# A change to a kernel

A Trainium2 kernel in Tile. Each change is traced through the code before it is run; then its result is given, and at the end why.

## The inputs

From the reference program:

~~~python
D_MODEL = 1024
BATCH = 1
SEQ = 1024
DEPTH = 2
N_MIXERS = 4
RMS_EPS = 1e-6
NEG = -1e30
D_FF = -(-(8 * D_MODEL) // (3 * 256)) * 256
HEAD_DIM = 64
ATT_HEADS = D_MODEL // HEAD_DIM
ROPE_DIM = HEAD_DIM // 4
ROPE_THETA = 500000.0
S5_GROUP = 16
S5_GROUPS = D_MODEL // S5_GROUP
S5_STATE = 64
S5_DT_MIN = 1e-3
S5_DT_MAX = 1e-1
DIL_PATTERNS = ((128, 1), (512, 4), (2048, 16))
DIL_BLOCK = 128
HGRN_HEAD_DIM = 128
HGRN_HEADS = D_MODEL // HGRN_HEAD_DIM
HGRN_CHUNK = 64
MOBA_BLOCK = 256
MOBA_TOPK = 3
MOBA_Q_CHUNK = 32
kernel_name = "hybrid_s5_dilated_hgrn2_moba_trunk"
~~~

The reference program's inputs, by name, type and shape:

~~~text
x: float32 [1, 1024, 1024]
positions: int32 [1, 1024]
norm_mix: float32 [2, 1024]
norm_ffn: float32 [2, 1024]
norm_final: float32 [1024]
s5_a_re: float32 [1, 64, 64]
s5_a_im: float32 [1, 64, 64]
s5_log_dt: float32 [1, 64]
s5_b_re: float32 [1, 64, 64, 16]
s5_b_im: float32 [1, 64, 64, 16]
s5_c_re: float32 [1, 64, 16, 64]
s5_c_im: float32 [1, 64, 16, 64]
s5_d: float32 [1, 1024]
s5_w_glu: float32 [1, 1024, 2048]
s5_b_glu: float32 [1, 2048]
dil_w_qkv: float32 [1, 1024, 3072]
dil_w_o: float32 [1, 1024, 1024]
hgrn_w_in: float32 [0, 1024, 4096]
hgrn_lower_bound: float32 [2, 1024]
hgrn_norm: float32 [0, 128]
hgrn_w_o: float32 [0, 1024, 1024]
moba_w_qkv: float32 [0, 1024, 3072]
moba_w_o: float32 [0, 1024, 1024]
ffn_w_gate_up: float32 [2, 1024, 5632]
ffn_w_down: float32 [2, 2816, 1024]
~~~

## The kernel

This version passes the check below. Parts that the changes do not touch are left out, as marked.

~~~python
import math
from contextlib import ExitStack
import numpy as np
import concourse.bass as bass
import concourse.tile as tile
from concourse import mybir
F32 = mybir.dt.float32
F32R = mybir.dt.float32r
I32 = mybir.dt.int32
AF = mybir.ActivationFunctionType
ALU = mybir.AluOpType
PSUM = bass.MemoryType.PSUM
DRAM = bass.MemoryType.DRAM
D = 1024
S = 1024
NT = 8
DFF = 2816
NF = DFF // 128
HEADS = 16
EPS = 1e-6
NEG = -1e30
MAGIC = 12582912.0
# ... lines 23 to 28 left out
PI_SAFE = 3.1415925
ROPE_THETA = 500000.0
def shape_constants():
    ident = np.eye(128, dtype=np.float32)
    i16 = np.tile(np.eye(16, dtype=np.float32), (8, 1))
    p = np.arange(128)[:, None]
    u = np.arange(1024)[None, :]
    delta = p + 896 - u
    c = ((delta >= 0) & (delta <= 128)).astype(np.float64)
# ... lines 38 to 40 left out
    inv = (np.float32(ROPE_THETA) ** (-np.arange(0, 16, 2, dtype=np.float32) / np.float32(16))).astype(np.float32)
    inv = np.broadcast_to(inv[None, :], (128, 8)).copy()
    return {"ident": ident, "i16": i16, "lc": lc, "inv": inv}
def trunk(tc, a, out, dbg=None):
    nc = tc.nc
    V, A, G, T = nc.vector, nc.scalar, nc.gpsimd, nc.tensor
    top = ExitStack()
    const = top.enter_context(tc.tile_pool(name="const", bufs=1))
    wpool = top.enter_context(tc.tile_pool(name="wpool", bufs=3))
    big = top.enter_context(tc.tile_pool(name="big", bufs=32))
    t2p = top.enter_context(tc.tile_pool(name="t2p", bufs=5))
    cnt = [0]
    def uid(s):
        cnt[0] += 1
        return f"{s}_{cnt[0]}"
    def B4(name, dt=F32, shape=(128, 1024)):
        return big.tile(list(shape), dt, tag="b4", name=uid(name))
    def T2(name, dt=F32, shape=(128, 512)):
        return t2p.tile(list(shape), dt, tag="t2", name=uid(name))
    def dump(name, ap):
        if dbg is not None and name in dbg:
            nc.sync.dma_start(dbg[name], ap)
    def copy(o, i):
        A.activation(o, i, AF.Copy)
    ident = const.tile([128, 128], F32, name="ident")
    nc.sync.dma_start(ident, a["ident"])
    vec = const.tile([128, 56], F32, name="vec")
    ones_c = const.tile([128, 1], F32, name="ones_c")
    V.memset(ones_c, 1.0 / D)
    mhalf = const.tile([128, 8], F32, name="mhalf")
    V.memset(mhalf, -0.5)
    halfpi = const.tile([128, 1], F32, name="halfpi")
    V.memset(halfpi, math.pi / 2)
    def load_w(src, g=None, view=(8, 128)):
        raw = wpool.tile([128, 1024], F32, tag="raw", name=uid("wraw"), bufs=2)
        hi = whl.tile([128, 1024], F32R, tag="whi", name=uid("whi"), bufs=3)
        lo = whl.tile([128, 1024], F32R, tag="wlo", name=uid("wlo"), bufs=3)
        for dst, s in src:
            nc.sync.dma_start(dst(raw), s)
        if g is not None:
            r3 = raw.rearrange("p (k c) -> p k c", k=view[0])
            G.tensor_tensor(r3, r3, g.unsqueeze(2).to_broadcast([128, view[0], view[1]]), op=ALU.mult)
        copy(hi, raw)
        V.tensor_sub(lo, raw, hi.bitcast(F32))
        return hi, lo
    def w_cols(w, c0):
        return [(lambda r: r.rearrange("p (k c) -> p k c", k=8),
                 w[:, c0:c0 + 128].rearrange("(k p) c -> p k c", p=128))]
    def w_rows(w, k):
        return [(lambda r: r, w[k * 128:(k + 1) * 128, :])]
    def mm3(ps, lh, ll, rh, rl, first, last):
        T.matmul(ps, lh, rh, start=first, stop=False)
        T.matmul(ps, lh, rl, start=False, stop=False)
        T.matmul(ps, ll, rh, start=False, stop=last)
    def sincos(pool, shape, theta, tag):
        n = pool.tile(shape, F32, name=tag + "_n")
        V.tensor_scalar(n, theta, 1.0 / (2 * math.pi), MAGIC, op0=ALU.mult, op1=ALU.add)
        V.tensor_scalar(n, n, MAGIC, None, op0=ALU.subtract)
# ... lines 99 to 102 left out
        co = pool.tile(shape, F32, name=tag + "_c")
        si = pool.tile(shape, F32, name=tag + "_s")
        A.activation(si, theta, AF.Sin)
        A.activation(co, n, AF.Sin, bias=halfpi, scale=-1.0)
        return co, si
    def exp_acc(pool, shape, x, tag):
        n = pool.tile(shape, F32, name=tag + "_n")
        r = pool.tile(shape, F32, name=tag + "_r")
        q = pool.tile(shape, F32, name=tag + "_q")
        e = pool.tile(shape, I32, name=tag + "_e")
        V.tensor_scalar(r, x, -87.0, 88.0, op0=ALU.max, op1=ALU.min)
        V.tensor_scalar(n, r, LOG2E, MAGIC, op0=ALU.mult, op1=ALU.add)
        V.tensor_scalar(n, n, MAGIC, None, op0=ALU.subtract)
        V.scalar_tensor_tensor(r, n, -LN2_HI, r, op0=ALU.mult, op1=ALU.add)
        V.scalar_tensor_tensor(r, n, -LN2_LO, r, op0=ALU.mult, op1=ALU.add)
        V.tensor_scalar(e, n, 127.0, 8388608.0, op0=ALU.add, op1=ALU.mult)
        V.tensor_scalar(q, r, 1.0 / 5040, None, op0=ALU.mult)
        for cst in (1.0 / 720, 1.0 / 120, 1.0 / 24, 1.0 / 6, 0.5, 1.0):
            V.scalar_tensor_tensor(q, q, cst, r, op0=ALU.add, op1=ALU.mult)
        o = pool.tile(shape, F32, name=tag + "_o")
        V.scalar_tensor_tensor(o, q, 1.0, e.bitcast(F32), op0=ALU.add, op1=ALU.mult)
        return o
    s5 = ExitStack()
    s5b = s5.enter_context(tc.tile_pool(name="s5b", bufs=6))
    def SB(name, dt=F32, shape=(128, 1024)):
        return s5b.tile(list(shape), dt, tag="s5b", name=uid(name))
    sm = s5.enter_context(tc.tile_pool(name="sm", bufs=1))
    kp = s5.enter_context(tc.tile_pool(name="kp", bufs=1))
    ptr = s5.enter_context(tc.tile_pool(name="ptr", bufs=4, space=PSUM))
    pey = s5.enter_context(tc.tile_pool(name="pey", bufs=2, space=PSUM))
    dram = s5.enter_context(tc.tile_pool(name="scr", bufs=1, space=DRAM))
    def PT(name):
        return ptr.tile([128, 512], F32, tag="ptr", name=uid(name))
    st = sm.tile([32, 2, 128], F32, name="st")
    ldt = sm.tile([32, 2], F32, name="ldt")
    ldx = sm.tile([32, 2, 64], F32, name="ldx")
    vst = sm.tile([56, 128], F32, name="vst")
# ... lines 140 to 147 left out
    i16 = sm.tile([128, 16], F32, name="i16")
    A.dma_start(i16, a["i16"])
    bt = B4("bt", shape=(128, 2, 32, 16))
    craw = B4("craw", shape=(128, 2, 4, 2, 64))
    gb = T2("gb", shape=(128, 32, 16))
    for ri, nm in ((0, "s5_b_re"), (1, "s5_b_im")):
        A.dma_start(bt[:, ri], a[nm][0].rearrange("(q e) p c -> (e p) q c", e=2))
    for e in range(2):
        gsrc = a["norm_mix"][0].rearrange("(q e c) -> e q c", e=2, c=16)[e]
        A.dma_start(gb[64 * e:64 * e + 64], gsrc.unsqueeze(0).to_broadcast([64, 32, 16]))
    for ri, nm in ((0, "s5_c_re"), (1, "s5_c_im")):
        for b in range(4):
            for e in range(2):
                cs = a[nm][0].rearrange("(b q e) c p -> b e q c p", b=4, e=2)[b, e]
                A.dma_start(craw[:, ri, b, e], cs)
    X = []
    ss = sm.tile([128, 8], F32, name="ss")
    xv = a["x"][0].rearrange("(m j) d -> j m d", j=8)
    for j in range(8):
        xj = B4(f"x{j}")
        nc.sync.dma_start(xj, xv[j])
        X.append(xj)
        junk = B4("junk")
        A.activation(junk, xj, AF.Square, accum_out=ss[:, j:j + 1])
    V.tensor_scalar(ss, ss, 1.0 / D, EPS, op0=ALU.mult, op1=ALU.add)
    rs0 = sm.tile([128, 8], F32, name="rs0")
    G.tensor_tensor(rs0, ss, mhalf, op=ALU.pow)
    V.tensor_copy(ldx, ldt.unsqueeze(2).to_broadcast([32, 2, 64]))
    pp = PT("pp")
    T.transpose(pp[:, 0:32], st[:, 0], ident[:32, :32])
    T.transpose(pp[:, 32:64], st[:, 1], ident[:32, :32])
    T.transpose(pp[:, 64:96], ldx.rearrange("q e p -> q (e p)"), ident[:32, :32])
    T.transpose(pp[:, 96:152], vst, ident[:56, :56])
    lam = sm.tile([128, 3, 32], F32, name="lam")
    V.tensor_copy(lam.rearrange("p a q -> p (a q)"), pp[:, 0:96])
    copy(vec, pp[:, 96:152])
    bglu, g_mix1, g_ffn, dsk, g_mix0 = vec[:, 0:16], vec[:, 16:24], (vec[:, 24:32], vec[:, 32:40]), vec[:, 40:48], vec[:, 48:56]
    dt_ = exp_acc(sm, [128, 32], lam[:, 2], "edt")
    xe = sm.tile([128, 2, 32], F32, name="xe")
    V.tensor_mul(xe[:, 0], lam[:, 0], dt_)
    V.tensor_scalar(xe[:, 1], xe[:, 0], 8.0, None, op0=ALU.mult)
    ang = sm.tile([128, 8, 32], F32, name="ang")
    V.tensor_mul(ang[:, 0], lam[:, 1], dt_)
    n0 = sm.tile([128, 32], F32, name="n0")
    V.tensor_scalar(n0, ang[:, 0], 1.0 / (2 * math.pi), MAGIC, op0=ALU.mult, op1=ALU.add)
    V.tensor_scalar(n0, n0, MAGIC, None, op0=ALU.subtract)
# ... lines 194 to 198 left out
    mag = exp_acc(sm, [128, 2, 32], xe, "emag")
    pw = sm.tile([128, 2, 9, 32], F32, name="pw")
# ... lines 201 to 204 left out
    fr = sm.tile([128, 2, 32], F32, name="fr")
    ft = sm.tile([128, 3, 32], F32, name="ft")
# ... lines 207 to 218 left out
    bb = B4("bb", shape=(128, 2, 32, 16))
    btm = B4("btm", shape=(128, 2, 32, 16))
    V.tensor_mul(bt, bt, gb.unsqueeze(1).to_broadcast([128, 2, 32, 16]))
    def bc16(ap):
        return ap.unsqueeze(2).to_broadcast([128, 32, 16])
# ... lines 224 to 229 left out
    pt = sm.tile([128, 2, 4, 32], F32, name="pt")
# ... lines 231 to 234 left out
        dst = pw[:, :, lo_ + 1:lo_ + 1 + n]
# ... lines 236 to 241 left out
    pwr = sm.tile([128, 2, 8, 32], F32, name="pwr")
    for j in range(8):
        G.tensor_copy(pwr[:, :, j], pw[:, :, 8 - j])
    ct = B4("ct", shape=(128, 2, 32, 16))
    for ri in range(2):
# ... lines 247 to 250 left out
    tabs = [[B4(f"tab{ri}{h}", shape=(128, 16, 64)) for h in range(2)] for ri in range(2)]
    seam = sm.tile([128, 2, 2, 32], F32, name="seam")
    for h in range(2):
        tcs, tsn = tabs[0][h], tabs[1][h]
        qs = slice(16 * h, 16 * h + 16)
# ... lines 256 to 259 left out
        for k in range(1, 6):
# ... lines 261 to 268 left out
            V.tensor_mul(t2[:, :, :n], tcs[:, :, 0:n], wi)
            G.tensor_sub(tcs[:, :, n:2 * n], tcs[:, :, n:2 * n], t1[:, :, :n])
            G.tensor_add(tsn[:, :, n:2 * n], tsn[:, :, n:2 * n], t2[:, :, :n])
    V.tensor_mul(seam[:, 0, 0], mag[:, 1], wc[:, 7])
    V.tensor_copy(seam[:, 0, 1], seam[:, 0, 0])
    V.tensor_mul(seam[:, 1, 1], mag[:, 1], ws[:, 7])
    V.tensor_scalar(seam[:, 1, 0], seam[:, 1, 1], -1.0, None, op0=ALU.mult)
    dg = sm.tile([128, 8], F32, name="dg")
    V.tensor_mul(dg, dsk, g_mix0)
    rho = [sm.tile([128, 2, 4, 64], F32, name=f"rho{i}") for i in range(2)]
    bbd = [sm.tile([128, 2, 4, 32], F32, name=f"bbd{i}") for i in range(2)]
    kbuf = [sm.tile([128, 256], F32, name=f"kbuf{i}") for i in range(2)]
    sst = [sm.tile([128, 2, 4, 129], F32, name=f"sst{i}") for i in range(2)]
    for i in range(2):
        G.memset(rho[i], 0.0)
        G.memset(bbd[i], 0.0)
        G.memset(kbuf[i], 0.0)
        G.memset(sst[i], 0.0)
    scr = dram.tile([8, 128, 256], F32, name="scr")
    xts = top.enter_context(tc.tile_pool(name="xts", bufs=1, space=DRAM)).tile([8, 128, 1024], F32, name="xts")
    ZH, ZL = [], []
    for t in range(NT):
        qs = slice(4 * t, 4 * t + 4)
        pb = t % 2
        xt = B4(f"xT{t}")
        for hf in range(2):
            p = PT("pxT")
            for jj in range(4):
                T.transpose(p[:, jj * 128:(jj + 1) * 128], X[4 * hf + jj][:, 128 * t:128 * t + 128], ident)
            copy(xt[:, 512 * hf:512 * hf + 512], p)
        nc.sync.dma_start(xts[t], xt)
        u = SB("u", shape=(128, 8, 8, 16))
        for j in range(8):
            A.activation(u[:, :, j], X[j][:, 128 * t:128 * t + 128].rearrange("m (g c) -> m g c", c=16),
                         AF.Copy, scale=rs0[:, j:j + 1])
        U = SB("U", shape=(128, 8, 128))
        for hf in range(2):
            p = PT("pU")
            for gg in range(4):
                T.transpose(p[:, gg * 128:(gg + 1) * 128], u[:, 4 * hf + gg].rearrange("m j c -> m (j c)"), ident)
            copy(U[:, 4 * hf:4 * hf + 4].rearrange("p g m -> p (g m)"), p)
        def apw(tab, ri):
            return tab[:, ri, 0:8, qs].rearrange("p d q -> p q d").unsqueeze(3).to_broadcast([128, 4, 8, 16])
        def abc(tab, ri):
            return tab[:, ri, qs].unsqueeze(2).to_broadcast([128, 4, 8, 16])
        def cprod(dst, tab, mat, nm):
            m2 = SB(nm + "m", shape=(128, 2, 4, 8, 16))
            V.tensor_mul(dst[:, 0], apw(tab, 0), abc(mat, 0))
            V.tensor_mul(m2[:, 0], apw(tab, 1), abc(mat, 1))
            V.tensor_mul(dst[:, 1], apw(tab, 0), abc(mat, 1))
            V.tensor_mul(m2[:, 1], apw(tab, 1), abc(mat, 0))
            G.tensor_sub(dst[:, 0], dst[:, 0], m2[:, 0])
            G.tensor_add(dst[:, 1], dst[:, 1], m2[:, 1])
        P = SB("P", shape=(128, 2, 4, 8, 16))
        cprod(P, pwr, bb, "P")
        P0 = SB("P0", shape=(128, 2, 4, 128))
        for ri in range(2):
            p = PT("pP")
            for q in range(4):
                T.transpose(p[:, q * 128:(q + 1) * 128], P[:, ri, q].rearrange("p j c -> p (j c)"), ident)
            copy(P0[:, ri].rearrange("p q x -> p (q x)"), p)
        E = pey.tile([128, 2, 4, 128], F32, tag="ey", name=uid("E"))
        for ri in range(2):
            for q in range(4):
                for e in range(2):
                    T.matmul(E[64 * e:64 * e + 64, ri, q], P0[:, ri, q, 64 * e:64 * e + 64], U[:, 2 * q + e],
                             start=True, stop=True)
        tcs = tabs[0][t // 4][:, 4 * (t % 4):4 * (t % 4) + 4].unsqueeze(2).to_broadcast([128, 4, 2, 64])
        tsn = tabs[1][t // 4][:, 4 * (t % 4):4 * (t % 4) + 4].unsqueeze(2).to_broadcast([128, 4, 2, 64])
        R = B4("R", shape=(128, 2, 2, 4, 64))
        R2 = B4("R2", shape=(128, 2, 2, 4, 64))
        def ev(ri):
            return E[:, ri].rearrange("p q (s m) -> p q s m", s=2)
        def rv(tl, ri):
            return tl[:, :, ri].rearrange("p s q m -> p q s m")
        V.tensor_mul(rv(R, 0), ev(0), tcs)
        V.tensor_mul(rv(R2, 0), ev(1), tsn)
        V.tensor_mul(rv(R, 1), ev(1), tcs)
        V.tensor_mul(rv(R2, 1), ev(0), tsn)
        G.tensor_add(R[:, :, 0], R[:, :, 0], R2[:, :, 0])
        G.tensor_sub(R[:, :, 1], R[:, :, 1], R2[:, :, 1])
        copy(rho[pb][:, :, :, 1:64],
             mag[:, 1, qs].unsqueeze(1).unsqueeze(3).to_broadcast([128, 2, 4, 63]))
        W = B4("W", shape=(128, 2, 2, 4, 64))
        rflat = rho[pb].rearrange("p r q m -> p (r q m)")
        V.tensor_tensor_scan(W[:, 0].rearrange("p r q m -> p (r q m)"), rflat,
                             R[:, 0].rearrange("p r q m -> p (r q m)"), 0.0, ALU.mult, ALU.add)
        sx = kp.tile([128, 2, 2, 4, 1], F32, tag="sx", name=uid("sx"), bufs=2)
        V.tensor_mul(sx[:, 0], W[:, 0, :, :, 63:64], seam[:, 0, :, qs].unsqueeze(3))
        for ri in range(2):
            V.tensor_mul(sx[:, 1, ri], W[:, 0, 1 - ri, :, 63:64], seam[:, 1, ri, qs].unsqueeze(2))
        V.tensor_add(sx[:, 0], sx[:, 0], sx[:, 1])
        V.tensor_add(R[:, 1, :, :, 0:1], R[:, 1, :, :, 0:1], sx[:, 0])
        V.tensor_tensor_scan(W[:, 1].rearrange("p r q m -> p (r q m)"), rflat,
                             R[:, 1].rearrange("p r q m -> p (r q m)"), 0.0, ALU.mult, ALU.add)
        sd = sst[pb]
        R3 = B4("R3", shape=(128, 2, 4, 2, 64))
        def wv(ri):
            return W[:, :, ri].rearrange("p s q m -> p q s m")
        def sv(ri):
            return sd[:, ri, :, 1:129].rearrange("p q (s m) -> p q s m", s=2)
        V.tensor_mul(sv(0), wv(0), tcs)
        V.tensor_mul(R3[:, 0], wv(1), tsn)
        V.tensor_mul(sv(1), wv(1), tcs)
        V.tensor_mul(R3[:, 1], wv(0), tsn)
        G.tensor_sub(sd[:, 0, :, 1:129], sd[:, 0, :, 1:129], R3[:, 0].rearrange("p q s m -> p q (s m)"))
        G.tensor_add(sd[:, 1, :, 1:129], sd[:, 1, :, 1:129], R3[:, 1].rearrange("p q s m -> p q (s m)"))
        GG = B4("GG", shape=(128, 2, 4, 8, 16))
        m2 = B4("Gm", shape=(128, 2, 4, 8, 16))
        nct = kp.tile([128, 4, 16], F32, tag="nct", name=uid("nct"), bufs=2)
        V.tensor_scalar(nct, ct[:, 1, qs], -1.0, None, op0=ALU.mult)
        ncb = nct.unsqueeze(2).to_broadcast([128, 4, 8, 16])
        V.tensor_mul(GG[:, 0], apw(pw, 0), abc(ct, 0))
        V.tensor_mul(m2[:, 0], apw(pw, 1), abc(ct, 1))
        V.tensor_mul(GG[:, 1], apw(pw, 0), ncb)
        V.tensor_mul(m2[:, 1], apw(pw, 1), abc(ct, 0))
        G.tensor_sub(GG, GG, m2)
        for e in range(2):
            copy(bbd[pb][64 * e:64 * e + 64, :, :, 16 * e:16 * e + 16], bb[64 * e:64 * e + 64, :, qs])
        pk = PT("pk")
        for q in range(4):
            for ri in range(2):
                T.matmul(pk[32 * q:32 * q + 32, 0:128], bbd[pb][:, ri, q], GG[:, ri, q].rearrange("p d c -> p (d c)"),
                         start=(ri == 0), stop=(ri == 1))
        copy(kbuf[pb][:, 128:256], pk[:, 0:128])
        V.scalar_tensor_tensor(kbuf[pb][:, 128:144], i16, dg[:, t:t + 1], kbuf[pb][:, 128:144], op0=ALU.mult, op1=ALU.add)
        nc.sync.dma_start(scr[t], kbuf[pb])
        T0 = B4("T0", shape=(128, 8, 128))
        sview = scr[t].rearrange("(g c) w -> c g w", c=16)
        for j in range(8):
            nc.sync.dma_start(T0[16 * j:16 * j + 16], sview[:, :, 128 - 16 * j:256 - 16 * j])
        Y = pey.tile([128, 2, 4, 128], F32, tag="ey", name=uid("Y"))
        for e in range(2):
            for q in range(4):
                T.matmul(Y[:, e, q], U[:, 2 * q + e], T0[:, 2 * q + e], start=True, stop=False)
                for ri in range(2):
                    T.matmul(Y[:, e, q], sd[64 * e:64 * e + 64, ri, q, 0:128],
                             GG[64 * e:64 * e + 64, ri, q].rearrange("p d c -> p (d c)"),
                             start=False, stop=(ri == 1))
        Z = B4("Z", shape=(128, 8, 4, 2, 16))
        for e in range(2):
            A.activation(Z[:, :, :, e].rearrange("m i q c -> m q i c"),
                         Y[:, e].rearrange("m q (i c) -> m q i c", c=16), AF.Gelu_apprx_tanh)
        zh, zl = B4(f"zh{t}", F32R), B4(f"zl{t}", F32R)
        for hf in range(2):
            p = PT("pZ")
            for ii in range(4):
                T.transpose(p[:, ii * 128:(ii + 1) * 128], Z[:, 4 * hf + ii].rearrange("m q e c -> m (q e c)"), ident)
            cs = slice(512 * hf, 512 * hf + 512)
            copy(zh[:, cs], p)
            V.tensor_sub(zl[:, cs], p, zh[:, cs].bitcast(F32))
        ZH.append(zh)
        ZL.append(zl)
        dump(f"z{t}", zh.bitcast(F32))
        dump(f"zl{t}", zl.bitcast(F32))
    s5.close()
    whl = top.enter_context(tc.tile_pool(name="whl", bufs=3))
    hlp = top.enter_context(tc.tile_pool(name="hlp", bufs=8))
    rpool = top.enter_context(tc.tile_pool(name="rpool", bufs=1))
    ff = ExitStack()
    pm = ff.enter_context(tc.tile_pool(name="pm", bufs=8, space=PSUM))
    def PB(name):
        return pm.tile([128, 512], F32, tag="b", name=uid(name))
    def half(ap, hf):
        return ap[:, 512 * hf:512 * hf + 512]
    HH, HL = [], []
    acc = B4("acc0")
    accv = acc.rearrange("p (m i) -> p i m", i=8)
    for m in range(NT):
        wv_ = load_w(w_cols(a["s5_w_glu"][0], 128 * m))
        wg_ = load_w(w_cols(a["s5_w_glu"][0], 1024 + 128 * m))
        ps = [[PB("glu") for _ in range(2)] for _ in range(2)]
        for k in range(NT):
            ks = slice(128 * k, 128 * k + 128)
            for hf in range(2):
                for vg, w in ((0, wv_), (1, wg_)):
                    mm3(ps[hf][vg], w[0][:, ks], w[1][:, ks], half(ZH[k], hf), half(ZL[k], hf), k == 0, k == NT - 1)
        hh = B4(f"hh{m}", F32R)
        hl = hlp.tile([128, 1024], F32R, tag="hl", name=uid("hl"))
        xt = B4("xtl")
        nc.sync.dma_start(xt, xts[m])
        for hf in range(2):
            sg = T2("sg")
            A.activation(sg, ps[hf][1], AF.Sigmoid, bias=bglu[:, 8 + m:9 + m])
            V.scalar_tensor_tensor(sg, ps[hf][0], bglu[:, m:m + 1], sg, op0=ALU.add, op1=ALU.mult)
            V.tensor_add(sg, sg, half(xt, hf))
            sg3 = sg.rearrange("p (i m) -> p i m", i=4)
            hs = slice(4 * hf, 4 * hf + 4)
            hv = hh.rearrange("p (m i) -> p i m", i=8)[:, hs]
            lv = hl.rearrange("p (m i) -> p i m", i=8)[:, hs]
            copy(hv, sg3)
            V.tensor_sub(lv, sg3, hv.bitcast(F32))
            if m == 0:
                A.activation(accv[:, hs], sg3, AF.Square)
            else:
                A.activation(sg, sg, AF.Square)
                G.tensor_add(accv[:, hs], accv[:, hs], sg3)
# ... lines 466 to 468 left out
    def rstd_compact(acc, nm):
        p = PB("st")
        for b in range(8):
            T.matmul(p[:, b:b + 1], acc[:, 128 * b:128 * b + 128], ones_c, start=True, stop=True)
        ms = rpool.tile([128, 8], F32, name=nm + "_ms")
        V.tensor_scalar(ms, p[:, 0:8], EPS, None, op0=ALU.add)
        r = rpool.tile([128, 8], F32, name=nm + "_r")
        G.tensor_tensor(r, ms, mhalf, op=ALU.pow)
        return r
    def rstd_bcast(acc, nm):
        r = rstd_compact(acc, nm)
        rb = B4(nm + "rb")
        for hf in range(2):
            p = PB("rb")
            for b in range(4):
                c = 4 * hf + b
                T.matmul(p[:, 128 * b:128 * b + 128], r[:, c:c + 1].to_broadcast([128, 128]), ident, start=True, stop=True)
            copy(half(rb, hf), p)
        return rb
    def gate_up(layer, acc):
        w = a["ffn_w_gate_up"][layer]
        g = g_ffn[layer]
        hid = []
        rb = None
        for m in range(NF):
            wg_ = load_w(w_cols(w, 128 * m), g)
            wu_ = load_w(w_cols(w, DFF + 128 * m), g)
            ps = [[PB("gu") for _ in range(2)] for _ in range(2)]
            for k in range(NT):
                ks = slice(128 * k, 128 * k + 128)
                for hf in range(2):
                    for vg, ww in ((0, wg_), (1, wu_)):
                        mm3(ps[hf][vg], ww[0][:, ks], ww[1][:, ks], half(HH[k], hf), half(HL[k], hf), k == 0, k == NT - 1)
            if rb is None:
                rb = rstd_bcast(acc, f"ffn{layer}")
            hd = B4(f"hid{layer}_{m}")
            for hf in range(2):
                s_ = T2("s_")
                V.tensor_mul(s_, ps[hf][0], half(rb, hf))
                V.tensor_mul(half(hd, hf), ps[hf][1], half(rb, hf))
                A.activation(s_, s_, AF.Silu)
                G.tensor_mul(half(hd, hf), half(hd, hf), s_)
            hid.append(hd)
        return hid
    def split_half(src, hf):
        h_, l_ = T2("sh", F32R), T2("sl", F32R)
        copy(h_, half(src, hf))
        V.tensor_sub(l_, half(src, hf), h_.bitcast(F32))
        return h_, l_
    def down_feature(src, w, acc, tag):
        nk = len(src)
        for hf in range(2):
            ps = [PB("dn") for _ in range(8)]
            for k0 in range(0, nk, 2):
                ws_ = [load_w(w_rows(w, k)) for k in (k0, k0 + 1)]
                ss_ = [split_half(src[k], hf) for k in (k0, k0 + 1)]
                for m in range(NT):
# ... lines 526 to 542 left out
    hid = gate_up(0, acc)
# ... lines 544 to 547 left out
    at = ExitStack()
    am = at.enter_context(tc.tile_pool(name="am", bufs=1))
    pqk = at.enter_context(tc.tile_pool(name="pqk", bufs=1, space=PSUM))
    psc = at.enter_context(tc.tile_pool(name="psc", bufs=2, space=PSUM))
    ptp = at.enter_context(tc.tile_pool(name="ptp", bufs=2, space=PSUM))
    pov = at.enter_context(tc.tile_pool(name="pov", bufs=1, space=PSUM))
    lc = B4("lc")
    nc.sync.dma_start(lc, a["lc"])
    posi = am.tile([128, 8], I32, name="posi")
    nc.sync.dma_start(posi, a["positions"][0].rearrange("(t p) -> p t", p=128))
    inv = am.tile([128, 8], F32, name="inv")
    nc.sync.dma_start(inv, a["inv"])
    posf = am.tile([128, 8], F32, name="posf")
    V.tensor_copy(posf, posi)
    th = am.tile([128, 8, 8], F32, name="th")
# ... lines 563 to 565 left out
    O = [None] * 8
    def w_qk(p, kq):
        ks = slice(512 * kq, 512 * kq + 512)
        r = []
        for x in range(2):
            c0 = 1024 * x + 128 * p
            r.append((lambda rw, x=x: rw.rearrange("p (k x c) -> p k x c", k=4, x=2)[:, :, x],
                      wqkv[ks, c0:c0 + 128].rearrange("(k p) c -> p k c", p=128)))
        return r
    def w_v(p, kq):
        ks = slice(512 * kq, 512 * kq + 512)
        c0 = 2048 + 128 * p
        return [(lambda rw: rw.rearrange("p (k c) -> p k c", k=4),
                 wqkv[ks, c0:c0 + 256].rearrange("(k p) c -> p k c", p=128))]
    vt = {}
    qkst = {}
    def proj256(ws_, tau):
        p = pqk.tile([128, 512], F32, tag="qk", name=uid("pqk"))
        ts_ = slice(128 * tau, 128 * tau + 128)
        for k in range(NT):
            w = ws_[k // 4]
            cs = slice(256 * (k % 4), 256 * (k % 4) + 256)
            mm3(p[:, 0:256], HH[k][:, ts_], HL[k][:, ts_], w[0][:, cs], w[1][:, cs], k == 0, k == NT - 1)
        return p
    def stage_v(p):
        ws_ = [load_w(w_v(p, kq), g_mix1[:, 4 * kq:4 * kq + 4], (4, 256)) for kq in range(2)]
        tl = [B4(f"v{p}_{i}", F32R, (128, 8, 2, 64)) for i in range(4)]
        for tau in range(8):
            ps = proj256(ws_, tau)
            for i in range(4):
                src = ps[:, 64 * i:64 * i + 64]
                A.activation(tl[i][:, tau, 0], src, AF.Copy, scale=rs1[:, tau:tau + 1])
                V.scalar_tensor_tensor(tl[i][:, tau, 1], src, rs1[:, tau:tau + 1], tl[i][:, tau, 0].bitcast(F32),
                                       op0=ALU.mult, op1=ALU.subtract)
        for i in range(4):
            vt[2 * p + i] = tl[i]
    def stage_qk(p):
        ws_ = [load_w(w_qk(p, kq), g_mix1[:, 4 * kq:4 * kq + 4], (4, 256)) for kq in range(2)]
        nat = [B4(f"nat{p}{i}", shape=(128, 4, 4, 64)) for i in range(2)]
        for tau in range(8):
# ... lines 606 to 608 left out
        for hf in range(2):
            tl = nat[hf]
            rp = T2("rp", shape=(128, 4, 4, 4, 8))
            cb = rc[:, 4 * hf:4 * hf + 4].unsqueeze(2).to_broadcast([128, 4, 4, 8])
            sb = rsn[:, 4 * hf:4 * hf + 4].unsqueeze(2).to_broadcast([128, 4, 4, 8])
            x1, x2 = tl[:, :, :, 0:8], tl[:, :, :, 8:16]
            G.tensor_mul(rp[:, 0], x1, cb)
            G.tensor_mul(rp[:, 1], x2, sb)
# ... lines 617 to 619 left out
            G.tensor_add(x2, rp[:, 2], rp[:, 3])
        Q = [B4(f"Q{p}{h}", F32R) for h in range(2)]
        KH = [B4(f"KH{p}{h}", F32R) for h in range(2)]
        KL = B4(f"KL{p}", F32R)
        for hf in range(2):
            cs = slice(512 * hf, 512 * hf + 512)
            for x in range(2):
                pt_ = ptp.tile([128, 512], F32, tag="pt", name=uid("ptqk"))
# ... lines 628 to 630 left out
                for h in range(2):
                    own = slice(64 * h, 64 * h + 64)
                    oth = slice(64 - 64 * h, 128 - 64 * h)
                    if x == 0:
                        copy(Q[h][own, cs], pt_[own])
                        V.tensor_sub(Q[h][oth, cs], pt_[own], Q[h][own, cs].bitcast(F32))
                    else:
                        copy(KH[h][own, cs], pt_[own])
                        copy(KH[h][oth, cs], pt_[own])
                if x == 1:
                    for h in range(2):
                        own = slice(64 * h, 64 * h + 64)
                        V.tensor_sub(KL[own, cs], pt_[own], KH[h][own, cs].bitcast(F32))
        qkst[p] = (Q, KH, KL)
    def stage_attn(p):
        Q, KH, KL = qkst.pop(p)
        o = B4(f"o{p}")
        O[p] = o
        for h in range(2):
            own = slice(64 * h, 64 * h + 64)
            v = vt.pop(2 * p + h)
            den = am.tile([128, 8], F32, tag="den", name=uid("den"), bufs=2)
            pos = [None] * 8
            for gq in range(4):
                for i in (2 * gq, 2 * gq + 1):
                    n = 128 * (i + 1)
                    qs = slice(128 * i, 128 * i + 128)
                    sc = psc.tile([128, 1024], F32, tag="sc", name=uid("sc"))
                    for c0 in range(0, n, 512):
                        w = min(512, n - c0)
                        T.matmul(sc[:, c0:c0 + w], Q[h][:, qs], KH[h][:, c0:c0 + w], start=True, stop=False)
                        T.matmul(sc[:, c0:c0 + w], Q[h][own, qs], KL[own, c0:c0 + w], start=False, stop=True)
                    s_ = B4("s_")
                    mx = am.tile([128, 2], F32, tag="mx", name=uid("mx"), bufs=4)
                    V.tensor_tensor_reduce(s_[:, 0:n], sc[:, 0:n], lc[:, 896 - 128 * i:1024], op0=ALU.add, op1=ALU.max,
                                           scale=1.0, scalar=-3.0e38, accum_out=mx[:, 0:1])
                    V.tensor_scalar(mx[:, 1:2], mx[:, 0:1], -0.125, None, op0=ALU.mult)
                    A.activation(s_[:, 0:n], s_[:, 0:n], AF.Exp, bias=mx[:, 1:2], scale=0.125, accum_out=den[:, i:i + 1])
                    pos[i] = s_
                po = pov.tile([128, 256], F32, tag="po", name=uid("po"))
                nj = 2 * gq + 2
                for jp in range(gq + 1):
                    pt_ = ptp.tile([128, 2, 2, 128], F32, tag="pt", name=uid("ptp"))
# ... lines 674 to 703 left out
                rd = am.tile([128, 2], F32, tag="rd", name=uid("rd"), bufs=2)
                V.reciprocal(rd, den[:, 2 * gq:2 * gq + 2])
                pr = ptp.tile([128, 512], F32, tag="pt", name=uid("prd"))
                for ii in range(2):
                    T.matmul(pr[:, 128 * ii:128 * ii + 128], rd[:, ii:ii + 1].to_broadcast([128, 128]), ident, start=True, stop=True)
                rdb = am.tile([64, 256], F32, tag="rdb", name=uid("rdb"), bufs=1)
                copy(rdb, pr[0:64, 0:256])
                ol = am.tile([64, 256], F32, tag="ol", name=uid("ol"), bufs=1)
# ... lines 712 to 722 left out
    pm = ff.enter_context(tc.tile_pool(name="pm2", bufs=8, space=PSUM))
    acc = B4("acc2")
    down_feature(O, a["dil_w_o"][0], acc, "h2")
    hid = gate_up(1, acc)
    gf = B4("gf")
    nc.sync.dma_start(gf, a["norm_final"].unsqueeze(0).to_broadcast([128, 1024]))
    identr = const.tile([128, 128], F32R, name="identr")
    copy(identr, ident)
    wd = a["ffn_w_down"][1]
    for hf in range(2):
# ... lines 733 to 742 left out
        for tt in range(4):
# ... lines 744 to 748 left out
            fs = rpool.tile([128, 4], F32, tag="fs", name=uid("fs"), bufs=2)
# ... lines 750 to 761 left out
_INS = ["x", "positions", "norm_mix", "norm_ffn", "norm_final", "s5_a_re", "s5_a_im", "s5_log_dt", "s5_b_re",
        "s5_b_im", "s5_c_re", "s5_c_im", "s5_d", "s5_w_glu", "s5_b_glu", "dil_w_qkv", "dil_w_o", "ffn_w_gate_up",
        "ffn_w_down"]
def kernel(**inputs):
# ... lines 766 to 771 left out
    for name, arr in data.items():
        arrays[f"in_{name}_dram"] = arr
        aps[name] = nc.dram_tensor(f"in_{name}_dram", arr.shape, mybir.dt.from_np(arr.dtype), kind="ExternalInput").ap()
    out = nc.dram_tensor("out_0_dram", (1, S, D), F32, kind="ExternalOutput").ap()
# ... lines 776 to 780 left out
~~~

## The check

Each version is built for the chip and then run in the instruction-level simulator with its race detector on. The run must end, and the outputs must be finite and agree with the reference within bounds. A version can fail by a data race, a semaphore race, a deadlock, NaN or inf, wrong values, a read of memory that it has not written, or a refusal by the build. The simulator fills memory that was never written with NaN and refuses most reads of bytes that still belong to an earlier tile. Tile gives a tile its slot at its first write; tiles of one tag take their slots in the order in which the code first writes them, while other ready work may be reordered; a deadlock over slots is found when the kernel is built.

## Change 1, to the kernel above

~~~diff
--- before.py
+++ after.py
@@ -47,14 +47,17 @@
     top = ExitStack()
     const = top.enter_context(tc.tile_pool(name="const", bufs=1))
     wpool = top.enter_context(tc.tile_pool(name="wpool", bufs=3))
-    big = top.enter_context(tc.tile_pool(name="big", bufs=32))
+    zpool = top.enter_context(tc.tile_pool(name="zpool", bufs=16))
     t2p = top.enter_context(tc.tile_pool(name="t2p", bufs=5))
     cnt = [0]
     def uid(s):
         cnt[0] += 1
         return f"{s}_{cnt[0]}"
+    cur = {}
     def B4(name, dt=F32, shape=(128, 1024)):
-        return big.tile(list(shape), dt, tag="b4", name=uid(name))
+        return cur["big"].tile(list(shape), dt, tag="b4", name=uid(name))
+    def Z4(name, dt=F32, shape=(128, 1024)):
+        return zpool.tile(list(shape), dt, tag="z4", name=uid(name))
     def T2(name, dt=F32, shape=(128, 512)):
         return t2p.tile(list(shape), dt, tag="t2", name=uid(name))
     def dump(name, ap):
@@ -123,9 +126,7 @@
         V.scalar_tensor_tensor(o, q, 1.0, e.bitcast(F32), op0=ALU.add, op1=ALU.mult)
         return o
     s5 = ExitStack()
-    s5b = s5.enter_context(tc.tile_pool(name="s5b", bufs=6))
-    def SB(name, dt=F32, shape=(128, 1024)):
-        return s5b.tile(list(shape), dt, tag="s5b", name=uid(name))
+    cur["big"] = s5.enter_context(tc.tile_pool(name="big5", bufs=23))
     sm = s5.enter_context(tc.tile_pool(name="sm", bufs=1))
     kp = s5.enter_context(tc.tile_pool(name="kp", bufs=1))
     ptr = s5.enter_context(tc.tile_pool(name="ptr", bufs=4, space=PSUM))
@@ -164,7 +165,7 @@
     ss = sm.tile([128, 8], F32, name="ss")
     xv = a["x"][0].rearrange("(m j) d -> j m d", j=8)
     for j in range(8):
-        xj = B4(f"x{j}")
+        xj = Z4(f"x{j}")
         nc.sync.dma_start(xj, xv[j])
         X.append(xj)
         junk = B4("junk")
@@ -287,9 +288,14 @@
     scr = dram.tile([8, 128, 256], F32, name="scr")
     xts = top.enter_context(tc.tile_pool(name="xts", bufs=1, space=DRAM)).tile([8, 128, 1024], F32, name="xts")
     ZH, ZL = [], []
-    for t in range(NT):
-        qs = slice(4 * t, 4 * t + 4)
-        pb = t % 2
+    def apw(tab, ri, qs):
+        return tab[:, ri, 0:8, qs].rearrange("p d q -> p q d").unsqueeze(3).to_broadcast([128, 4, 8, 16])
+    def abc(tab, ri, qs):
+        return tab[:, ri, qs].unsqueeze(2).to_broadcast([128, 4, 8, 16])
+    def tabq(ri, t):
+        return tabs[ri][t // 4][:, 4 * (t % 4):4 * (t % 4) + 4].unsqueeze(2).to_broadcast([128, 4, 2, 64])
+    us, Us, Ps, Gs, Ts, Es = {}, {}, {}, {}, {}, {}
+    def st_x(t):
         xt = B4(f"xT{t}")
         for hf in range(2):
             p = PT("pxT")
@@ -297,44 +303,83 @@
                 T.transpose(p[:, jj * 128:(jj + 1) * 128], X[4 * hf + jj][:, 128 * t:128 * t + 128], ident)
             copy(xt[:, 512 * hf:512 * hf + 512], p)
         nc.sync.dma_start(xts[t], xt)
-        u = SB("u", shape=(128, 8, 8, 16))
+    def st_u(t):
+        u = B4("u", shape=(128, 8, 8, 16))
         for j in range(8):
             A.activation(u[:, :, j], X[j][:, 128 * t:128 * t + 128].rearrange("m (g c) -> m g c", c=16),
                          AF.Copy, scale=rs0[:, j:j + 1])
-        U = SB("U", shape=(128, 8, 128))
+        U = B4("U", shape=(128, 8, 128))
         for hf in range(2):
             p = PT("pU")
             for gg in range(4):
                 T.transpose(p[:, gg * 128:(gg + 1) * 128], u[:, 4 * hf + gg].rearrange("m j c -> m (j c)"), ident)
             copy(U[:, 4 * hf:4 * hf + 4].rearrange("p g m -> p (g m)"), p)
-        def apw(tab, ri):
-            return tab[:, ri, 0:8, qs].rearrange("p d q -> p q d").unsqueeze(3).to_broadcast([128, 4, 8, 16])
-        def abc(tab, ri):
-            return tab[:, ri, qs].unsqueeze(2).to_broadcast([128, 4, 8, 16])
-        def cprod(dst, tab, mat, nm):
-            m2 = SB(nm + "m", shape=(128, 2, 4, 8, 16))
-            V.tensor_mul(dst[:, 0], apw(tab, 0), abc(mat, 0))
-            V.tensor_mul(m2[:, 0], apw(tab, 1), abc(mat, 1))
-            V.tensor_mul(dst[:, 1], apw(tab, 0), abc(mat, 1))
-            V.tensor_mul(m2[:, 1], apw(tab, 1), abc(mat, 0))
-            G.tensor_sub(dst[:, 0], dst[:, 0], m2[:, 0])
-            G.tensor_add(dst[:, 1], dst[:, 1], m2[:, 1])
-        P = SB("P", shape=(128, 2, 4, 8, 16))
-        cprod(P, pwr, bb, "P")
-        P0 = SB("P0", shape=(128, 2, 4, 128))
+        Us[t] = U
+    def st_p(t):
+        qs = slice(4 * t, 4 * t + 4)
+        P = B4("P", shape=(128, 2, 4, 8, 16))
+        m2 = B4("Pm", shape=(128, 2, 4, 8, 16))
+        V.tensor_mul(P[:, 0], apw(pwr, 0, qs), abc(bb, 0, qs))
+        V.tensor_mul(m2[:, 0], apw(pwr, 1, qs), abc(bb, 1, qs))
+        V.tensor_mul(P[:, 1], apw(pwr, 0, qs), abc(bb, 1, qs))
+        G.tensor_mul(m2[:, 1], apw(pwr, 1, qs), abc(bb, 0, qs))
+        G.tensor_sub(P[:, 0], P[:, 0], m2[:, 0])
+        G.tensor_add(P[:, 1], P[:, 1], m2[:, 1])
+        Ps[t] = P
+    def st_pt(t):
+        P = Ps[t]
+        P0 = B4("P0", shape=(128, 2, 4, 128))
         for ri in range(2):
             p = PT("pP")
             for q in range(4):
                 T.transpose(p[:, q * 128:(q + 1) * 128], P[:, ri, q].rearrange("p j c -> p (j c)"), ident)
             copy(P0[:, ri].rearrange("p q x -> p (q x)"), p)
+        Ps[t] = P0
+    def st_g(t):
+        qs = slice(4 * t, 4 * t + 4)
+        GG = B4("GG", shape=(128, 2, 4, 8, 16))
+        m2 = B4("Gm", shape=(128, 2, 4, 8, 16))
+        nct = kp.tile([128, 4, 16], F32, tag="nct", name=uid("nct"), bufs=2)
+        V.tensor_scalar(nct, ct[:, 1, qs], -1.0, None, op0=ALU.mult)
+        ncb = nct.unsqueeze(2).to_broadcast([128, 4, 8, 16])
+        V.tensor_mul(GG[:, 0], apw(pw, 0, qs), abc(ct, 0, qs))
+        V.tensor_mul(m2[:, 0], apw(pw, 1, qs), abc(ct, 1, qs))
+        V.tensor_mul(GG[:, 1], apw(pw, 0, qs), ncb)
+        V.tensor_mul(m2[:, 1], apw(pw, 1, qs), abc(ct, 0, qs))
+        G.tensor_sub(GG, GG, m2)
+        Gs[t] = GG
+    def st_k(t):
+        qs = slice(4 * t, 4 * t + 4)
+        pb = t % 2
+        GG = Gs[t]
+        for e in range(2):
+            copy(bbd[pb][64 * e:64 * e + 64, :, :, 16 * e:16 * e + 16], bb[64 * e:64 * e + 64, :, qs])
+        pk = PT("pk")
+        for q in range(4):
+            for ri in range(2):
+                T.matmul(pk[32 * q:32 * q + 32, 0:128], bbd[pb][:, ri, q], GG[:, ri, q].rearrange("p d c -> p (d c)"),
+                         start=(ri == 0), stop=(ri == 1))
+        copy(kbuf[pb][:, 128:256], pk[:, 0:128])
+        V.scalar_tensor_tensor(kbuf[pb][:, 128:144], i16, dg[:, t:t + 1], kbuf[pb][:, 128:144], op0=ALU.mult, op1=ALU.add)
+        nc.sync.dma_start(scr[t], kbuf[pb])
+        T0 = B4("T0", shape=(128, 8, 128))
+        sview = scr[t].rearrange("(g c) w -> c g w", c=16)
+        for j in range(8):
+            nc.sync.dma_start(T0[16 * j:16 * j + 16], sview[:, :, 128 - 16 * j:256 - 16 * j])
+        Ts[t] = T0
+    def st_e(t):
+        qs = slice(4 * t, 4 * t + 4)
+        pb = t % 2
+        P0, U = Ps.pop(t), Us[t]
+        copy(rho[pb][:, :, :, 1:64],
+             mag[:, 1, qs].unsqueeze(1).unsqueeze(3).to_broadcast([128, 2, 4, 63]))
         E = pey.tile([128, 2, 4, 128], F32, tag="ey", name=uid("E"))
         for ri in range(2):
             for q in range(4):
                 for e in range(2):
                     T.matmul(E[64 * e:64 * e + 64, ri, q], P0[:, ri, q, 64 * e:64 * e + 64], U[:, 2 * q + e],
                              start=True, stop=True)
-        tcs = tabs[0][t // 4][:, 4 * (t % 4):4 * (t % 4) + 4].unsqueeze(2).to_broadcast([128, 4, 2, 64])
-        tsn = tabs[1][t // 4][:, 4 * (t % 4):4 * (t % 4) + 4].unsqueeze(2).to_broadcast([128, 4, 2, 64])
+        tcs, tsn = tabq(0, t), tabq(1, t)
         R = B4("R", shape=(128, 2, 2, 4, 64))
         R2 = B4("R2", shape=(128, 2, 2, 4, 64))
         def ev(ri):
@@ -347,8 +392,12 @@
         V.tensor_mul(rv(R2, 1), ev(0), tsn)
         G.tensor_add(R[:, :, 0], R[:, :, 0], R2[:, :, 0])
         G.tensor_sub(R[:, :, 1], R[:, :, 1], R2[:, :, 1])
-        copy(rho[pb][:, :, :, 1:64],
-             mag[:, 1, qs].unsqueeze(1).unsqueeze(3).to_broadcast([128, 2, 4, 63]))
+        Es[t] = R
+    def st_s(t):
+        qs = slice(4 * t, 4 * t + 4)
+        pb = t % 2
+        R = Es.pop(t)
+        tcs, tsn = tabq(0, t), tabq(1, t)
         W = B4("W", shape=(128, 2, 2, 4, 64))
         rflat = rho[pb].rearrange("p r q m -> p (r q m)")
         V.tensor_tensor_scan(W[:, 0].rearrange("p r q m -> p (r q m)"), rflat,
@@ -373,30 +422,8 @@
         V.tensor_mul(R3[:, 1], wv(0), tsn)
         G.tensor_sub(sd[:, 0, :, 1:129], sd[:, 0, :, 1:129], R3[:, 0].rearrange("p q s m -> p q (s m)"))
         G.tensor_add(sd[:, 1, :, 1:129], sd[:, 1, :, 1:129], R3[:, 1].rearrange("p q s m -> p q (s m)"))
-        GG = B4("GG", shape=(128, 2, 4, 8, 16))
-        m2 = B4("Gm", shape=(128, 2, 4, 8, 16))
-        nct = kp.tile([128, 4, 16], F32, tag="nct", name=uid("nct"), bufs=2)
-        V.tensor_scalar(nct, ct[:, 1, qs], -1.0, None, op0=ALU.mult)
-        ncb = nct.unsqueeze(2).to_broadcast([128, 4, 8, 16])
-        V.tensor_mul(GG[:, 0], apw(pw, 0), abc(ct, 0))
-        V.tensor_mul(m2[:, 0], apw(pw, 1), abc(ct, 1))
-        V.tensor_mul(GG[:, 1], apw(pw, 0), ncb)
-        V.tensor_mul(m2[:, 1], apw(pw, 1), abc(ct, 0))
-        G.tensor_sub(GG, GG, m2)
-        for e in range(2):
-            copy(bbd[pb][64 * e:64 * e + 64, :, :, 16 * e:16 * e + 16], bb[64 * e:64 * e + 64, :, qs])
-        pk = PT("pk")
-        for q in range(4):
-            for ri in range(2):
-                T.matmul(pk[32 * q:32 * q + 32, 0:128], bbd[pb][:, ri, q], GG[:, ri, q].rearrange("p d c -> p (d c)"),
-                         start=(ri == 0), stop=(ri == 1))
-        copy(kbuf[pb][:, 128:256], pk[:, 0:128])
-        V.scalar_tensor_tensor(kbuf[pb][:, 128:144], i16, dg[:, t:t + 1], kbuf[pb][:, 128:144], op0=ALU.mult, op1=ALU.add)
-        nc.sync.dma_start(scr[t], kbuf[pb])
-        T0 = B4("T0", shape=(128, 8, 128))
-        sview = scr[t].rearrange("(g c) w -> c g w", c=16)
-        for j in range(8):
-            nc.sync.dma_start(T0[16 * j:16 * j + 16], sview[:, :, 128 - 16 * j:256 - 16 * j])
+    def st_y(t):
+        sd, U, T0, GG = sst[t % 2], Us.pop(t), Ts.pop(t), Gs.pop(t)
         Y = pey.tile([128, 2, 4, 128], F32, tag="ey", name=uid("Y"))
         for e in range(2):
             for q in range(4):
@@ -409,7 +436,10 @@
         for e in range(2):
             A.activation(Z[:, :, :, e].rearrange("m i q c -> m q i c"),
                          Y[:, e].rearrange("m q (i c) -> m q i c", c=16), AF.Gelu_apprx_tanh)
-        zh, zl = B4(f"zh{t}", F32R), B4(f"zl{t}", F32R)
+        Es[t] = Z
+    def st_z(t):
+        Z = Es.pop(t)
+        zh, zl = Z4(f"zh{t}", F32R), Z4(f"zl{t}", F32R)
         for hf in range(2):
             p = PT("pZ")
             for ii in range(4):
@@ -421,8 +451,33 @@
         ZL.append(zl)
         dump(f"z{t}", zh.bitcast(F32))
         dump(f"zl{t}", zl.bitcast(F32))
+    st_p(0)
+    st_u(0)
+    st_pt(0)
+    st_g(0)
+    st_k(0)
+    st_u(1)
+    for t in range(NT + 1):
+        if t < NT:
+            st_e(t)
+        if t + 1 < NT:
+            st_p(t + 1)
+        if t + 2 < NT:
+            st_u(t + 2)
+        if t < NT:
+            st_s(t)
+        if t + 1 < NT:
+            st_pt(t + 1)
+            st_g(t + 1)
+            st_k(t + 1)
+        if t < NT:
+            st_x(t)
+            st_y(t)
+        if t > 0:
+            st_z(t - 1)
     s5.close()
     whl = top.enter_context(tc.tile_pool(name="whl", bufs=3))
+    cur["big"] = top.enter_context(tc.tile_pool(name="big", bufs=16))
     hlp = top.enter_context(tc.tile_pool(name="hlp", bufs=8))
     rpool = top.enter_context(tc.tile_pool(name="rpool", bufs=1))
     ff = ExitStack()
@@ -435,13 +490,12 @@
     acc = B4("acc0")
     accv = acc.rearrange("p (m i) -> p i m", i=8)
     for m in range(NT):
-        wv_ = load_w(w_cols(a["s5_w_glu"][0], 128 * m))
-        wg_ = load_w(w_cols(a["s5_w_glu"][0], 1024 + 128 * m))
         ps = [[PB("glu") for _ in range(2)] for _ in range(2)]
-        for k in range(NT):
-            ks = slice(128 * k, 128 * k + 128)
+        for vg in range(2):
+            w = load_w(w_cols(a["s5_w_glu"][0], 1024 * vg + 128 * m))
             for hf in range(2):
-                for vg, w in ((0, wv_), (1, wg_)):
+                for k in range(NT):
+                    ks = slice(128 * k, 128 * k + 128)
                     mm3(ps[hf][vg], w[0][:, ks], w[1][:, ks], half(ZH[k], hf), half(ZL[k], hf), k == 0, k == NT - 1)
         hh = B4(f"hh{m}", F32R)
         hl = hlp.tile([128, 1024], F32R, tag="hl", name=uid("hl"))
@@ -491,17 +545,16 @@
         hid = []
         rb = None
         for m in range(NF):
-            wg_ = load_w(w_cols(w, 128 * m), g)
-            wu_ = load_w(w_cols(w, DFF + 128 * m), g)
             ps = [[PB("gu") for _ in range(2)] for _ in range(2)]
-            for k in range(NT):
-                ks = slice(128 * k, 128 * k + 128)
+            for vg in range(2):
+                ww = load_w(w_cols(w, DFF * vg + 128 * m), g)
                 for hf in range(2):
-                    for vg, ww in ((0, wg_), (1, wu_)):
+                    for k in range(NT):
+                        ks = slice(128 * k, 128 * k + 128)
                         mm3(ps[hf][vg], ww[0][:, ks], ww[1][:, ks], half(HH[k], hf), half(HL[k], hf), k == 0, k == NT - 1)
             if rb is None:
                 rb = rstd_bcast(acc, f"ffn{layer}")
-            hd = B4(f"hid{layer}_{m}")
+            hd = Z4(f"hid{layer}_{m}") if m < 16 else B4(f"hid{layer}_{m}")
             for hf in range(2):
                 s_ = T2("s_")
                 V.tensor_mul(s_, ps[hf][0], half(rb, hf))
@@ -589,7 +642,7 @@
         return p
     def stage_v(p):
         ws_ = [load_w(w_v(p, kq), g_mix1[:, 4 * kq:4 * kq + 4], (4, 256)) for kq in range(2)]
-        tl = [B4(f"v{p}_{i}", F32R, (128, 8, 2, 64)) for i in range(4)]
+        tl = [Z4(f"v{p}_{i}", F32R, (128, 8, 2, 64)) for i in range(4)]
         for tau in range(8):
             ps = proj256(ws_, tau)
             for i in range(4):
@@ -620,7 +673,7 @@
             G.tensor_add(x2, rp[:, 2], rp[:, 3])
         Q = [B4(f"Q{p}{h}", F32R) for h in range(2)]
         KH = [B4(f"KH{p}{h}", F32R) for h in range(2)]
-        KL = B4(f"KL{p}", F32R)
+        KL = Z4(f"KL{p}", F32R)
         for hf in range(2):
             cs = slice(512 * hf, 512 * hf + 512)
             for x in range(2):
@@ -644,7 +697,7 @@
         qkst[p] = (Q, KH, KL)
     def stage_attn(p):
         Q, KH, KL = qkst.pop(p)
-        o = B4(f"o{p}")
+        o = Z4(f"o{p}")
         O[p] = o
         for h in range(2):
             own = slice(64 * h, 64 * h + 64)
~~~

### Trace

1. Hunks in order.
 - Pools: `big` (32) goes; `zpool` gets 16 slots of tag `z4`; `B4` draws from `cur["big"]`; `Z4` is new.
 - `s5b` (6) goes; `big5` (23, tag `b4`) opens on `s5`.
 - `xj` moves from `B4` to `Z4`.
 - `apw`, `abc` take `qs`; `tabq` is new; the tile loop is split into `st_x, st_u, st_p, st_pt, st_g, st_k, st_e, st_s, st_y, st_z`, passing tiles through the dicts `us, Us, Ps, Gs, Ts, Es`. One product in `st_p` goes to GpSimd. `zh`, `zl` become `Z4`.
 - A driver loop of nine trips issues the stages.
 - After `s5.close()` a `big` of 16 opens.
 - GLU and gate_up load one weight at a time and finish one bank's chain before the next.
 - `hid` for m < 16, `v`, `KL` and `o` become `Z4`.

2. Space. After S5: 16 + 16 slots of 4 KiB replace 32, so no growth. During S5: 16 + 23 = 39 slots replace 32 + 6 = 38, growth 4096 bytes. Printed bytes per partition: const about 1344; wpool 2 × 4096 = 8192; t2p 5 × 2048 = 10240; zpool 65536; big5 94208. For `sm`: st, ldt, ldx, vst, i16, ss and rs0 about 2184; lam 384; `edt` 640; xe 256; ang 1024; n0 128; `emag` 1280; pw 2304; fr and ft 640; pt 1024; pwr 2048; seam 512; dg 32; rho 4096; bbd 2048; kbuf 2048; sst 8256. These sum to 28904. A `sincos` over eight angle rows in the omitted lines would add about 3072, giving 31976. `kp` is 640. The total is about 212136, against 208 KiB = 212992 as the Trainium skill's SBUF page gives it, approximately. It fits as printed with under 1 KiB to spare; omitted lines may hold more small tiles, so a refusal for space stays possible but is not shown.

3. New names. `cur["big"]` is set right after `s5 = ExitStack()`, before the first `B4("bt", ...)`. `Es[t]` holds R from `st_e` to `Es.pop(t)` in `st_s`, then Z from `st_y` to `st_z`; both happen in order for each t. `Ps[t]` holds P, then P0 after `st_pt`, then is popped by `st_e(t)` one trip later. `Us[t]` is made in trip t-2 and popped by `st_y(t)`. `us` is unused. Each key is written before it is read.

4. Double buffers. `st_k(t + 1)` writes `bbd` and `kbuf` of parity t+1 while parity t may be in use; parity t-1's matmuls and DMA are tracked accesses, so a wait is generated. `sst[t % 2]` is written by `st_s(t)` and read by `st_y(t)` in the same trip. `rho[pb]` is filled in `st_e(t)` and read in `st_s(t)`; column 0 stays at the memset zero. No unordered pair appears.

5. GpSimd operand: `G.tensor_mul(m2[:, 1], apw(pwr, 1, qs), abc(bb, 0, qs))` touches only SBUF tiles (`m2`, `pwr`, `bb`). The rule that GpSimd cannot touch PSUM is kept, and the values equal those of the old VectorE line.

6. Slots of `z4`. Eight X tiles are written first: slots 0 to 7. Then `st_z(0)` to `st_z(3)` each write `zh` and `zl`: 2, 4, 6, 8 tiles, filling slots 8 to 15. The ninth Z tile, `zh4`, is the 17th of the tag, so it needs some X tile released. Question: when does the first X go?

7. X readers. `ss` reads X early. `st_u(t)` reads all eight `X[j]`; the last is `st_u(7)`, issued in trip t = 5 by `st_u(t + 2)`, before `st_z(4)`. `st_x(t)` transposes `X[4 * hf + jj][:, 128 * t:...]`, so every X tile is read for every t, and `st_x(7)` is called in trip t = 7. `st_z(4)` is called in trip t = 5 (`st_z(t - 1)`), two trips earlier. So no X can be released until `st_x(7)` has run its transposes. The question becomes whether `st_x(7)` can overtake the stalled `zh4` write.

8. `st_x(7)` writes `xT7` (tag `b4`) and `PT("pxT")` (tag `ptr`, 4 PSUM slots). Its first transposes into `pxT` are the X reads. The first writes on `ptr` from trip 5's end are:
 - `st_z(4)`: pZ, pZ. `copy(zh[:, cs], p)` and the `zl` subtraction are the readers that release them; both need slots for `zh4` and `zl4`. Both pZ tiles stay: 2 of 4 slots held.
 - Trip 6: `st_pt(7)` pP, pP; `st_k(7)` pk; `st_x(6)` pxT, pxT. These readers write `b4` tiles or `kbuf`, so they can pass through the two remaining slots.
 - Trip 6: `st_z(5)`: pZ, pZ. Their readers write `zh5` and `zl5`, which come after `zh4` in `z4`. Both stay: 4 of 4 held.
 - Trip 7: `st_x(7)` pxT: no slot.
 Nothing in trip 7 before `st_x(7)` frees one: `st_e(7)` and `st_s(7)` use `pey` and `b4` only.

9. Could `pxT` of `st_x(7)` be written ahead of `pZ` of `st_z(5)`? Both carry tag `ptr`, and tiles of one tag are first written in code order, so it cannot. If `st_z(5)`'s transposes were themselves held back, `pxT` of tile 7 would still queue behind them. The cycle is closed: `zh4` waits for an X; X waits for `st_x(7)`; `st_x(7)` waits for a `ptr` slot; those slots wait for `zh4`, `zl4`, `zh5` and `zl5`.

10. Remaining places. In the GLU, `ps[hf][vg]` is now finished chain by chain, each chain alone in its own 2 KiB bank, with `k == 0` starting and `k == NT - 1` stopping; the sum order in each bank is unchanged. gate_up with `big` at 16: HH 8, acc 1, rb 1, six `hid` from m = 16 to 21, a total of 16, which fits. The attention order and much of `down_feature` are left out, so slot use of `z4` and `b4` there is not judged.

11. Weighing. Step 2 leaves a thin chance that the pools do not fit. Steps 6 to 9 give a slot cycle resting only on printed lines and holding on every schedule: sixteen `z4` slots are full after `st_z(3)`, while all X tiles stay live to `st_x(7)`, and the four `ptr` slots are blocked by `st_z(4)` and `st_z(5)`. The forecast is a deadlock over slots, found when the kernel is built.

Verdict before the run: it deadlocks (chance of passing: 5 in 100).

### Result

The version deadlocked.

~~~text
DeadlockException: Deadlock detected!
Tile wraw_302_1987 (needed by I-1990, InstDMACopy from kernel.py::82) is waiting for a slot of tag 'raw' of pool 'wpool' (bufs=2); all of that tag's slots are held by wraw_287_1857, wraw_290_1911.
Tile zh4_234_1546 (needed by I-1553, InstActivation from kernel.py::67) is waiting for a slot of tag 'z4' of pool 'zpool' (bufs=16); all of that tag's slots are held by x0_4_131, x1_6_135, x2_8_139, x3_10_143, x4_12_147, x5_14_151, x6_16_155, x7_18_159, zh0_118_846, zh1_147_1021, zh2_176_1196, zh3_205_1371, zl0_119_847, zl1_148_1022, zl2_177_1197, zl3_206_1372.
Tile pxT_270_1758 (needed by I-1759, InstMatmult from kernel.py::303) is waiting for a slot of tag 'ptr' of pool 'ptr' (bufs=4); all of that tag's slots are held by pZ_236_1548, pZ_237_1555, pZ_261_1701, pZ_262_1708.
If the tiles on a line above must be live at the same time, raise bufs= for their tag or give some of them another tag.
  line 829, in kernel: with tile.TileContext(nc) as tc:
~~~

## Trying a fix

Steps 6 to 9 found this: zh4_234 waits on zpool, whose 16 slots include x0 to x7; pxT_270, st_x(7)'s tile, waits on ptr, held by pZ_236, pZ_237, pZ_261 and pZ_262. The X reads must precede st_z(4), so st_x joins st_u.

~~~diff
--- before.py
+++ after.py
@@ -305,4 +305,5 @@
         nc.sync.dma_start(xts[t], xt)
     def st_u(t):
+        st_x(t)
         u = B4("u", shape=(128, 8, 8, 16))
         for j in range(8):
@@ -472,5 +473,4 @@
             st_k(t + 1)
         if t < NT:
-            st_x(t)
             st_y(t)
         if t > 0:
~~~

st_u(7) is called in trip 5, before st_z(4), so every X read now precedes zh4 and the eight X slots serve the last eight Z tiles. xT is still short-lived, and about 17 of the 23 b4 slots are live at the peak. The main risk was hidden until now: the left-out attention order may need more than 16 slots of the later big, or of zpool. The pool space does not change. Chance of passing: 70 in 100.

The patched version passed the check.

The run confirms that the cycle is gone and that no later pool shows a second fault; the patched version was not run on a chip. The patch cures the fault and keeps the change's pools and stages, but gives up a separate place for `st_x`. "The X reads must precede st_z(4)" is too strong: by the printed slot counts, `st_x(7)` in trip 6 before `st_z(5)`, with two `ptr` slots free, would also serve.

## Why change 1 failed

The deciding rule is stated with the check: tiles of one tag are first written in code order, so a transpose into a later `ptr` tile cannot pass the `pZ` tiles, even if it would free what they wait for.

Before the change, X shared 32 slots with the Z tiles, and each tile's X transposes preceded its own `zh`.

The `wraw` line is likely a consequence: a weight load whose later pools wait behind the S5 pools.

On a chip. The build stops while the instructions are being ordered, so no program exists and nothing reaches a chip.

The trace in hindsight. The forecast was right, and by the real cause. Steps 6 to 9 decided it, and their argument holds. Two details are loose: step 3 has `Us[t]` made in trip t-2 and `Ps[t]` popped one trip after `st_pt`, but `st_u(0)`, `st_u(1)` and `st_pt(0)` run before the loop; step 8 has `st_e(7)` and `st_s(7)` use `pey` and `b4` only, but they also write `rho`, `sst` and the `kp` tile `sx`, none of which holds a `ptr` slot. Recounted: the printed `sm` tiles sum to 28904 bytes, the step 2 total to 212136, and 39 slots against 38.

Step 2 rested partly on left-out lines, taking 3072 bytes for an unseen `sincos` call. The patched version keeps the same pools and passes, so its space doubt is settled, as are the GpSimd multiply of step 5, the chain order of step 10 and the later slot use that step 10 left unjudged. The trace did not foresee the `wraw` line.

To carry over. When a loop is split into stages and tiles are moved to a smaller pool, find the last stage that reads the old tiles, and check that it comes before the first write that needs their slots, or that it can still run while that write waits. For the second, count the PSUM tiles of one tag that the blocked write and the writes queued behind it hold in between.
